# A change to a kernel

A Trainium2 kernel in raw Bass. Each change is traced through the code before it is run; then its result is given, and at the end why.

## The inputs

From the reference program:

~~~python
D_MODEL = 1024
BATCH = 1
SEQ = 256
DEPTH = 1
N_META = 16
A_HEADS = 4
A_DK = 64
A_DV = 2 * A_DK
B_HEADS = 4
B_DQ = 128
B_DC = 256
B_DV = 128
IDX_HEADS = 8
IDX_DIM = 64
IDX_TOPK_MAX = 256
REL_BUCKETS = 32
REL_MAX_DIST = 128
N_BIAS_HEADS = A_HEADS + B_HEADS
D_FF = 2816
Q_BLOCK = 128
EPS = 1e-6
A_SCALE = A_DK ** -0.5
B_SCALE = B_DC ** -0.5
IN_SIZES = (
    A_HEADS * 2 * A_DK,
    A_HEADS * 2 * A_DK,
    A_HEADS * A_DV,
    B_HEADS * B_DQ,
    B_DC,
    IDX_HEADS * IDX_DIM,
    IDX_DIM,
    IDX_HEADS,
)
N_IN = sum(IN_SIZES)
IN_SPLITS = [int(v) for v in np.cumsum(IN_SIZES)[:-1]]
D_MIX = A_HEADS * A_DV + B_HEADS * B_DV
DEPTH_2 = 2
CHUNK = 64
A_HEADS_2 = 8
A_NOPE = 64
A_ROPE = 32
A_VDIM = 64
A_QLORA = 256
A_KVLORA = 128
ROPE_THETA = 10000.0
B_DIM = 64
POOL_WINDOWS = (2, 4, 8, 16)
POOL_CH = 64
A_WIDTH = A_HEADS_2 * A_VDIM
B_WIDTH = B_HEADS * B_DIM
C_WIDTH = len(POOL_WINDOWS) * POOL_CH
D_MIX_2 = A_WIDTH + B_WIDTH + C_WIDTH
N_GROUPS = 4
def setup_inputs(seed=0):
    out = dict(first_inputs(seed))
    for name, value in second_inputs(seed + 1).items():
        if name != "x":
            out[name + "_2"] = value
    return out
def setup_inputs(seed=0):
    import zlib
    import numpy as np
    out = dict(_drawn_inputs(seed))
    spreads = {}
    factors = {'b_kv_norm': 6.527,
     'b_q_norm': 4.509,
     'ffn2_norm': 2.79,
     'norm1_g_2': 3.168,
     'q_norm_g_2': 5.958,
     'kv_norm_g_2': 3.924,
     'pool_scale_2': 3.251,
     'b_group_2': 23.12,
     'b_expert_2': 23.821,
     'final_g_2': 7.846,
     'a_q_norm': 3.691,
     'a_k_norm': 3.504,
     'a_subln': 3.77,
     'norm2_g_2': 6.884}
    for name, (base, spread) in spreads.items():
        noise = np.random.default_rng([zlib.crc32(name.encode()), seed]).standard_normal(out[name].shape)
        drawn = base * np.exp(spread * noise) if base else spread * noise
        out[name] = __import__('jax').numpy.asarray(drawn.astype(out[name].dtype))
    for name, factor in factors.items():
        out[name] = (out[name] * factor).astype(out[name].dtype)
    return out
~~~

## The kernel

This version passes the check below. Parts that the changes do not touch are left out, as marked.

~~~python
from contextlib import ExitStack
import math
import numpy as np
import concourse.bass as bass
from concourse import mybir
F32 = mybir.dt.float32
F32R = mybir.dt.float32r
I32 = mybir.dt.int32
BF16 = mybir.dt.bfloat16
ALU = mybir.AluOpType
ACT = mybir.ActivationFunctionType
AX_X = mybir.AxisListType.X
P = 128
D = 1024
KT = D // P
NMETA, SEQ = 16, 256
T1 = NMETA + SEQ
T2 = SEQ
D_FF = 2816
FT = D_FF // P
FC = FT // 2
CH = KT * 256
AH, ADK, ADV = 4, 64, 128
BH, BDC = 4, 256
IH, TOPK = 8, 64
TOKENS1 = [(0, 128), (128, 128), (256, T1 - 256)]
BLOCKS1 = [(NMETA, 128), (NMETA + 128, 128)]
BLOCKS2 = [(0, 128), (128, 128)]
MH = 8
SH = 4
# ... lines 31 to 38 left out
EPS = 1e-6
LAM0 = 0.8 - 0.6 * math.exp(0.0)
GX = 384
ROW = 512
# ... lines 43 to 46 left out
G_AQ, G_AK, G_BKV, G_BQ, G_SUB = 64, 65, 66, 68, 70
G_QN, G_KVN, G_PS = 71, 75, 77
G_LAM = 81
# ... lines 50 to 57 stand in the diff
C_COS = C_NM + 384
# ... lines 59 to 61 left out
C_BE = C_IO + CAP
# ... lines 63 to 68 stand in the diff
    return ap.broadcast_to(shape)
def constants():
    c = np.zeros((P, C_ALL), np.float32)
# ... lines 72 to 78 stand in the diff
    c[:64, C_M2 + 192:C_M2 + 256] = NEG
    q = np.arange(T2)
    c[:, C_NM:C_NM + T2] = np.where(p[:, None] < q[None, :], 0.0, NEG)
    c[:, C_NM + T2:C_NM + 384] = np.where(p[:, None] < p[None, :], 0.0, NEG)
    inv = (np.float32(10000.0) ** (-np.arange(0, 32, 2, dtype=np.float32) / np.float32(32))).astype(np.float32)
    ang = np.arange(T2, dtype=np.float32)[:, None] * inv[None, :]
    cos, sin = np.cos(ang).T, np.sin(ang).T
    cos2, sin2 = np.concatenate([cos, cos]), np.concatenate([-sin, sin])
    s = 96.0 ** -0.5
    for j, t in enumerate((cos2 * s, sin2 * s, cos2, sin2)):
        c[64:96, C_COS + j * T2:C_COS + (j + 1) * T2] = t
    for g, w in enumerate((2, 4, 8, 16)):
        r = slice(64 * (g % 2), 64 * (g % 2) + 64)
        c[r, C_IC + (g // 2) * T2:C_IC + (g // 2 + 1) * T2] = 1.0 / np.minimum(q + 1.0, w)
    c[:, C_FO:C_FO + 32] = 32 - np.arange(32)
    n = 383 - np.arange(ROW)
    nf = np.maximum(n, 1).astype(np.float32)
    large = 16 + (np.log(nf / np.float32(16)) / np.float32(math.log(8)) * np.float32(16)).astype(np.int32)
    bucket = np.where(np.maximum(n, 0) < 16, np.maximum(n, 0), np.minimum(large, 31))
    b = np.zeros((32, 2 * ROW), np.float32)
    b[:, C_OH:C_OH + ROW] = np.arange(32)[:, None] == bucket[None, :]
# ... lines 100 to 107 stand in the diff
            if name not in sems:
                sems[name] = ctx.enter_context(nc.semaphore(name))
            return sems[name]
        def sb(name, shape, dt=F32):
# ... lines 112 to 114 left out
        xn = sb("xn", [P, KT, T1])
        sq = sb("sq", [P, 10, T1])
        root = sb("root", [P, 2, T1])
        rstd = sb("rstd", [P, 2, T1])
        mixT = sb("mixT", [P, KT, T1])
        G = sb("G", [P, 8, GX])
        cst = sb("cst", [P, C_ALL])
        gn = sb("gn", [P, G_ALL])
        w_uk = sb("w_uk", [P, 4, 256])
        w_uv = sb("w_uv", [P, 4, 2, P])
# ... lines 125 to 151 left out
        at = {}
# ... lines 153 to 167 left out
        uT = carve("uT", 0, 18, T1)
        va = carve("va", at["uT"], 3, 512)
        ikT = carve("ikT", at["va"], T1)
        iw = carve("iw", at["ikT"], 3, IH)
        qlT = carve("qlT", at["iw"], 8, T1)
# ... lines 173 to 178 stand in the diff
        aT = carve("aT", at["a_sb"], 2, 384)
        gb = carve("gb", at["aT"], 2, 272)
        score = carve("score", W0, 272)
        rel = carve("rel", W0 + 272, 4, 272)
# ... lines 183 to 224 left out
        otok = carve("otok", 0, 2, D)
# ... lines 226 to 244 stand in the diff
        X_LO = [0, 4]
        used = 0
        units = 0
        MOE_AT = []
# ... lines 249 to 260 left out
        def plan_proj(per_chunk):
            nonlocal units
            for n in per_chunk:
                units += n
                freed.append(("proj_ready", units))
# ... lines 266 to 272 stand in the diff
        A_FFN2 = len(freed)
        plan_ffn(1, 2)
        A_IN2, A_OUT2 = [], []
# ... lines 276 to 285 left out
        U1, U2 = sum(PER1), sum(PER2)
        SAVED2 = U2 - 2
        slot_of, loads_of, wait_of = [], [], []
        last = [None] * NS2
        count = [0] * NS2
        turn = 0
# ... lines 292 to 321 left out
        def up_view(n):
            return chunk(n).rearrange("p (k n) -> p k n", k=KT)
# ... lines 324 to 327 left out
        def loaded(eng, n):
            eng.wait_ge(slot_sem(n), 16 * loads_of[n])
        units_all = []
# ... lines 331 to 355 left out
        def unit_m(i, h):
            q0, nq = BLOCKS2[i]
            L = q0 + nq
            b = 64 * (h % 2)
            return dict(
                maps=1, nq=nq, L=L, q0=q0, kind="m", h=h, i=i,
                score=[[(qcat[0:96, h, q0:q0 + nq], kcat[0:96, h, 0:L])]],
                bias=cst[:, C_M2 + P * (1 - i):C_M2 + 256],
                v=[lambda k, nk: vm[0:nk, k, 64 * h:64 * h + 64]], base=b, M=64,
# ... lines 365 to 370 stand in the diff
        def steps(segment, *stages):
            a, b = segment
            for s in range(a, b + max(lag for _, lag in stages)):
                for stage, lag in stages:
                    if a <= s - lag < b:
                        stage(s - lag)
        def qcols(i):
            q0, nq = BLOCKS1[i]
            return q0, nq, q0 + nq
# ... lines 380 to 395 left out
        def _(pool):
            n_chain = 0
            def link(ins):
                nonlocal n_chain
                n_chain += 1
                ins.then_inc(S("pool_chain"), 1)
                pool.wait_ge(S("pool_chain"), n_chain)
# ... lines 403 to 405 left out
            src = spread(bias_rows.rearrange("(a h) n -> a (h n)", a=1), 0, P)
            pool.dma_start(bias_skew, src).then_inc(S("bias_skew_written"), 16)
            pool.wait_ge(S("bias_skew_written"), 16)
            for h in range(8):
                src = bass.AP(bias_skew.tensor, 127 + ROW * h, [[8 * ROW - 1, P], [1, GX]])
                pool.dma_start(G[:, h, :], src).then_inc(S("G_loaded"), 16)
            for g in range(*SEG_B):
                u = units_all[g]
                pool.wait_ge(S("G_loaded"), 16 * 8)
# ... lines 415 to 422 stand in the diff
                pool.wait_ge(S("small2_loaded"), 16 * (l + 1))
# ... lines 424 to 459 left out
        def _(act):
            n_chain = 0
            def link(ins):
                nonlocal n_chain
                n_chain += 1
                ins.then_inc(S("act_chain"), 1)
                act.wait_ge(S("act_chain"), n_chain)
# ... lines 467 to 473 left out
            act.dma_start(w_uk[:], wuk).then_inc(S("wuk_loaded"), 16)
            act.dma_start(w_uv[:], wuv).then_inc(S("wuv_loaded"), 16)
            act.dma_start(sm[:], small2[0]).then_inc(S("small2_loaded"), 16)
            for d in range(KT):
                act.wait_ge(S("xT_ready"), d + 1)
                copy(hT[:, d, :], bank[d][:, 0:T1], ACT.Copy).then_inc(S("input_saved"), 1)
# ... lines 480 to 491 stand in the diff
                off, T = span[n]
                for half in range(2):
                    if n == 0:
                        act.wait_ge(S("input_saved"), 4 * (half + 1))
                    else:
                        act.wait_ge(S("residual_ready"), 8 * (n - 1) + 4 * (half + 1))
# ... lines 498 to 500 left out
                    act.wait_ge(S("gains_loaded"), 16)
# ... lines 502 to 508 stand in the diff
                copy(w_hi[:, q % 2, :], chunk((A_FFN1, A_FFN2)[f] + q), ACT.Copy).then_inc(S("w_hi_ready"), 1)
# ... lines 510 to 538 left out
            def save(u, *ops):
                act.wait_ge(S("proj_ready"), u + 1)
                for op in ops[:-1]:
                    link(op())
                ops[-1]().then_inc(S("proj_saved"), 1)
# ... lines 544 to 569 left out
            def save_o(g):
# ... lines 571 to 573 left out
                src = bank[6 + g % 2][b:b + M, 0:nq * len(u["v"])]
                if len(u["v"]) == 2:
                    src = src.rearrange("p (c n) -> p c n", c=2)
                if u["kind"] == "a":
                    link(copy(u["out"], src, ACT.Copy))
                    copy(sq[:, u["h"], P * u["i"]:P * u["i"] + nq], src, ACT.Square).then_inc(S("o_saved"), 1)
                else:
                    copy(u["out"], src, ACT.Copy).then_inc(S("o_saved"), 1)
            squares(0)
# ... lines 583 to 640 stand in the diff
                squares(3 + 2 * l)
                u = U1 + U2 * l
# ... lines 643 to 653 left out
                save(u, lambda: copy(vb.rearrange("p t n -> p (t n)"), bank[u % 8][:, :], ACT.Copy))
                u += 1
                act.wait_ge(S("pad_ready"), l + 1)
# ... lines 657 to 664 stand in the diff
                                         bank[2 * (n % 2)][0:64, :].rearrange("p (h n) -> p h n", h=2),
                                         ACT.Copy, scale=96.0 ** -0.5).then_inc(S("q_nope_saved"), 1)
# ... lines 667 to 747 left out
        def _(pe):
            mm = nc.tensor.matmul
            def token_sum(dst, lhs, tiles, T):
                for j, t in enumerate(tiles):
                    ins = mm(dst, lhs, sq[:, t, 0:T], start=(j == 0), stop=(j == len(tiles) - 1))
                return ins
# ... lines 754 to 761 left out
            def ffn(f, at, n):
# ... lines 763 to 777 left out
                for c in range(FC):
# ... lines 779 to 781 left out
                    for h in range(2):
                        for d in range(KT):
                            last = c == FC - 1 and h == 1
                            ins = split_mm(bank[d][:, 0:FW[f]], down_part(w_hi, q)[:, h, P * d:P * d + P],
                                           down_part(w_lo, q)[:, h, P * d:P * d + P], 2 * (c % 4) + h, c == 0 and h == 0, last)
                            if last:
                                ins.then_inc(S("y_ready"), 1)
                    if c < FC - 1:
                        ins.then_inc(S("down_used"), 1)
            def split_mm(dst, hi, lo, k, first, last):
                T = dst.shape[1]
# ... lines 793 to 817 stand in the diff
                    pe.wait_ge(S("rotary_read"), 2 * ((base - U1) // U2) + 1)
            def feature_unit(u, base, at, c0, T, n=None, off=0):
# ... lines 820 to 829 stand in the diff
                if g >= 2:
                    pe.wait_ge(S("scores_taken"), g - 1)
                for m in range(u["maps"]):
                    parts = u["score"][m]
                    for j, (lhs, rhs) in enumerate(parts):
                        ins = mm(bank[2 * (g % 2) + m][0:u["nq"], 0:u["L"]], lhs, rhs,
                                 start=(j == 0), stop=(j == len(parts) - 1))
                ins.then_inc(S("scores_ready"), 1)
# ... lines 838 to 847 left out
            def pv(g):
                u = units_all[g]
                pe.wait_ge(S("aT_saved"), g + 1)
                if g >= 2:
                    pe.wait_ge(S("o_saved"), g - 1)
                nq, b, M = u["nq"], u["base"], u["M"]
                kts = key_tiles(u)
                for c, v in enumerate(u["v"]):
                    for k, nk in kts:
                        ins = mm(bank[6 + g % 2][b:b + M, nq * c:nq * c + nq], v(k, nk), aT[0:nk, g % 2, nq * k:nq * k + nq],
                                 start=(k == 0), stop=(k == len(kts) - 1))
                ins.then_inc(S("o_ready"), 1)
# ... lines 860 to 869 left out
# ... lines 870 to 949 stand in the diff
                n1 = 3 + 2 * l
                norm(n1)
                base = U1 + U2 * l
# ... lines 953 to 1021 left out
                for h in range(SH):
# ... lines 1023 to 1025 left out
                    mm(bank[h][:, P:T2], ones, ln[:, h, T2:384], start=False, stop=True,
                       skip_group_check=True).then_inc(S("later_ready"), 1)
                for h in range(SH):
                    b = 64 * (h % 2)
                    pe.wait_ge(S("stick_ready"), SH * l + h + 1)
                    mm(bank[4 + h][b:b + 64, 0:T2], vb[:, 0, 64 * h:64 * h + 64], ln[:, h, 0:T2], start=True, stop=True)
                    mm(bank[4 + h][b:b + 64, P:T2], vb[:, 1, 64 * h:64 * h + 64], ln[:, h, T2:384], start=False, stop=True,
                       skip_group_check=True).then_inc(S("stick_o_ready"), 1)
                pe.wait_ge(S("pool_d_ready"), l + 1)
# ... lines 1035 to 1041 stand in the diff
                for t in range(2):
                    for k in range(KT):
                        ins = mm(bank[0][:, 36 * t:36 * t + 36], xn[:, k, P * t:P * t + P], w_rt[:, k, :],
# ... lines 1045 to 1180 left out
        def _(dve):
            n_chain = 0
            V = nc.vector
            def link(ins):
                nonlocal n_chain
                n_chain += 1
# ... lines 1187 to 1196 stand in the diff
                off, T = span[n]
# ... lines 1198 to 1239 left out
                    split_hid(f, c + 2)
# ... lines 1241 to 1249 stand in the diff
                dve.wait_ge(S("scores_ready"), g + 1)
                nq, L = u["nq"], u["L"]
                bias = u["bias"]
                if u["kind"] == "b":
                    dve.wait_ge(S("bias_ready"), g - SEG_B[0] + 1)
                    bias = gb[0:nq, g % 2, 0:L]
# ... lines 1256 to 1302 left out
            V.tensor_tensor(btab[:, :], bank[7][0:8, :], bcst[0:8, C_OM:C_OM + ROW], ALU.add).then_inc(S("bias_rows_ready"), 1)
            norm(0)
# ... lines 1305 to 1326 stand in the diff
                for h in range(IH):
                    n = IH * i + h
                    dve.wait_ge(S("relu_ready"), n + 1)
                    prev = cst[0:nq, C_CM + 2 * P - q0:C_CM + 2 * P - q0 + L] if h == 0 else s
                    V.scalar_tensor_tensor(s, rel[0:nq, n % 4, 0:L], iw[0:nq, i, h:h + 1], prev, ALU.mult, ALU.add
                                           ).then_inc(S("score_added"), 1)
                    dve.wait_ge(S("score_added"), n + 1)
                for r in range(TOPK // 8):
                    link(V.max(top8[0:nq, :], s))
# ... lines 1336 to 1348 stand in the diff
            residual(2, 2, 0.5)
            for l in range(LAYERS):
                norm(3 + 2 * l)
                base = U1 + U2 * l
# ... lines 1353 to 1534 left out
def _pad_cols(w, n):
    return np.concatenate([w, np.zeros((w.shape[0], n - w.shape[1]), w.dtype)], axis=1)
def _pairs(a, b):
    return np.stack([a, b], axis=1).reshape(-1, P, CH)
def _layout(i):
    col = lambda v: np.ascontiguousarray(v.reshape(-1, P).T)
    parts = []
    for f in ("ffn1", "ffn2"):
# ... lines 1543 to 1549 stand in the diff
        w = i["w_in_2"][l]
        w = np.concatenate([w[:, 0:256], _pad_cols(w[:, 256:416], 256), w[:, 416:1440]], axis=1)
        stream += [_chunks(w), _row_chunks(i["w_out_2"][l])]
# ... lines 1553 to 1556 left out
        stream.append(np.concatenate([gu, d], axis=1).reshape(QUADS * QCH, P, CH))
# ... lines 1558 to 1572 left out
    rows = [i[f"a_lambda_{k}"][0] for k in ("q1", "k1", "q2", "k2")]
    for l in range(LAYERS):
        rows += [i["b_group_2"][l], i["b_expert_2"][l]]
    gains = [col(v) for v in norms] + [twice(i["a_q_norm"][0]), twice(i["a_k_norm"][0]), col(i["b_kv_norm"][0]),
                                       col(i["b_q_norm"][0]), col(i["a_subln"][0])]
    gains += [col(i["q_norm_g_2"][l]) for l in range(LAYERS)] + [col(i["kv_norm_g_2"][l]) for l in range(LAYERS)]
# ... lines 1579 to 1589 stand in the diff
        "wuv": i["b_w_uv"][0].reshape(4, 2, P, P).transpose(2, 0, 1, 3),
        "small2": np.stack(small2),
    }
def kernel(**inputs):
# ... lines 1594 to 1597 left out
    for name, a in _layout({k: np.asarray(v) for k, v in inputs.items()}).items():
        a = np.ascontiguousarray(a)
        arrays[f"in_{name}"] = a
        args.append(nc.dram_tensor(f"in_{name}", a.shape, mybir.dt.from_np(a.dtype), kind="ExternalInput").ap())
# ... lines 1602 to 1605 left out
~~~

## The check

Each version is built for the chip and then run in the instruction-level simulator with its race detector on. The run must end, and the outputs must be finite and agree with the reference within bounds. A version can fail by a data race, a semaphore race, a deadlock, NaN or inf, wrong values, a read of memory that it has not written, or a refusal by the build. The simulator fills memory that was never written with NaN and refuses most reads of bytes that still belong to an earlier tile.

## Change 1, to the kernel above

~~~diff
--- before.py
+++ after.py
@@ -50,8 +50,9 @@
 G_RB = G_LAM + 4 * ADK
 G_EPS = G_RB + LAYERS * 36
 EPS_AT = {1024: 0, 64: 1, 256: 2, 128: 3}
-G_ALL = G_EPS + len(EPS_AT)
-C_ID, C_ONE, C_BD, C_UP = 0, 128, 256, 384
+G_EPSH = G_EPS + len(EPS_AT)
+G_ALL = G_EPSH + 1
+C_ID, C_ONE, C_PICK, C_UP = 0, 128, 256, 384
 C_CM = 512
 C_M2 = C_CM + GX
 C_NM = C_M2 + 256
@@ -63,6 +64,8 @@
 C_ALL = C_BE + P
 C_OH = 0
 C_OM = ROW
+SPREADS = 8
+ROW_Q, ROW_C = 32, 36
 def spread(ap, axis, n):
     shape = list(ap.shape)
     shape[axis] = n
@@ -72,7 +75,9 @@
     p = np.arange(P)
     c[:, C_ID:C_ID + P] = np.eye(P)
     c[:, C_ONE:C_ONE + P] = 1.0
-    c[:, C_BD:C_BD + P] = (p[:, None] // 64) == (p[None, :] // 64)
+    c[0:64, C_PICK + 30] = 1.0
+    c[64:128, C_PICK + 31] = 1.0
+    c[:, C_PICK + 62 + 31] = 1.0
     c[:, C_UP:C_UP + P] = p[:, None] >= p[None, :]
     x = np.arange(GX)
     c[:, C_CM:C_CM + GX] = np.where(p[:, None] + 256 - x[None, :] >= 0, 0.0, NEG)
@@ -100,8 +105,15 @@
     b[:, C_OM:C_OM + ROW] = np.where(n >= 0, 0.0, NEG)
     c[:, C_IO:C_IO + CAP] = np.arange(CAP)
     c[:, C_BE:C_BE + P] = p[:, None] < p[None, :]
-    return c, b
-def build(nc, stream, gains, consts, bias_consts, x_tok, rel_bias, wuk, wuv, small2, out):
+    r = np.zeros((64, SPREADS, P), np.float32)
+    for t in range(8):
+        r[2 * t, t, 0:64] = 1.0
+        r[2 * t + 1, t, 64:128] = 1.0
+    r[ROW_C, BH, :] = 1.0
+    for h in range(BH):
+        r[ROW_Q + h, h, :] = 1.0
+    return c, b, r.reshape(64, SPREADS * P)
+def build(nc, stream, gains, consts, bias_consts, row_consts, x_tok, rel_bias, wuk, wuv, small2, out):
     with ExitStack() as ctx:
         sems = {}
         def S(name):
@@ -173,6 +185,7 @@
         ctok = carve("ctok", at["qlT"], 3, BDC)
         selb = carve("selb", at["ctok"], 3, T1)
         olT = carve("olT", at["selb"], 8, T1)
+        ql_sq = olT
         W0 = at["olT"]
         s_sb = carve("s_sb", W0, 2, 2, 272)
         a_sb = carve("a_sb", at["s_sb"], 2, 272)
@@ -226,19 +239,25 @@
         mix_flat = mixT.rearrange("p a b -> p (a b)")
         btab = mix_flat[0:8, 0:ROW]
         bcst = mix_flat[0:32, ROW:3 * ROW]
+        row_mat = mix_flat[0:64, 4 * T1:4 * T1 + SPREADS * P]
         assert AR - 3 * CH >= at["posm"]
         flat = lambda v: v.rearrange("p a b -> p (a b)")[:, 0:CH]
         slot_at = [ring[:, j, :] for j in range(NS)]
         slot_at += [flat(G), flat(mixT), flat(sq)] + [arena[:, AR - (j + 1) * CH:AR - j * CH] for j in range(3)]
         bank = [ctx.enter_context(nc.psum_tensor(f"bank{i}", [P, 512], F32)) for i in range(8)]
+        def y_half(d):
+            return bank[d // 2][:, T2 * (d % 2):T2 * (d % 2) + T2]
         bias_rows = nc.dram_tensor("bias_rows", (8, ROW), F32).ap()
         bias_skew = nc.dram_tensor("bias_skew", (P, 8 * ROW), F32).ap()
         comb_dram = nc.dram_tensor("comb_dram", (LAYERS, NE, T2), F32).ap()
         ident, ones = cst[:, C_ID:C_ID + P], cst[:, C_ONE:C_ONE + P]
-        bd64, upper = cst[:, C_BD:C_BD + P], cst[:, C_UP:C_UP + P]
+        upper = cst[:, C_UP:C_UP + P]
+        def pick_halves(t):
+            return cst[:, C_PICK + 30 - 2 * t:C_PICK + 62 - 2 * t]
+        def pick_all(row):
+            return cst[:, C_PICK + 62 + 31 - row:C_PICK + 62 + 63 - row]
         def gain(c):
             return gn[:, c:c + 1]
-        TOK1 = [(NMETA, T2)] * 4 + [(0, T1)] * 4 + [(NMETA, T2)] * 4 + [(0, T1)] * 2 + [(NMETA, T2)] * 4
         span = [(0, T1)] * 2 + [(NMETA, T2)] * 6
         freed = []
         used_at = [0, 0]
@@ -266,7 +285,7 @@
         A_FFN1 = len(freed)
         plan_ffn(0, 0)
         A_IN1 = len(freed)
-        PER1 = [2, 2, 2, 2, 3, 3, 2, 2, 2, 2, 2, 2]
+        PER1 = [2, 2, 2, 2, 2, 2, 2, 2, 2, 2, 5, 0]
         plan_proj(PER1)
         A_OUT1 = len(freed)
         plan_down(1, 4)
@@ -365,6 +384,10 @@
                 out=mixT[b:b + 64, h // 2, q0:q0 + nq])
         SEG_A = seg([unit_a(i, h) for i in range(2) for h in range(AH)])
         SEG_B = seg([unit_b(i, h) for i in range(2) for h in range(BH)])
+        SEG_1 = (SEG_A[0], SEG_B[1])
+        SUBLN = SEG_B[0] + 1
+        HEADS_ROOT, SUBLN_ROOT = 3, 4
+        SPREAD_USED = [2, 4, 6, 8, 10] + [11 + n for n in range(2 * AH)]
         SEG_M = [seg([unit_m(i, h) for i in range(2) for h in range(MH)]) for l in range(LAYERS)]
         def key_tiles(u):
             return [(k, min(P, u["L"] - P * k)) for k in range((u["L"] + P - 1) // P)]
@@ -415,8 +438,6 @@
                 pool.wait_ge(S("selected"), u["i"] + 1)
                 if g - SEG_B[0] >= 2:
                     pool.wait_ge(S("scores_taken"), g - 1)
-                else:
-                    pool.wait_ge(S("subln_done"), AH)
                 nc.gpsimd.tensor_tensor(gb[0:u["nq"], g % 2, 0:u["L"]], block_bias(4 + u["h"], u["i"], u["nq"], u["L"]),
                                         selb[0:u["nq"], u["i"], 0:u["L"]], ALU.add).then_inc(S("bias_ready"), 1)
             for l in range(LAYERS):
@@ -480,12 +501,13 @@
             act.wait_ge(S("lam_sums_ready"), 1)
             copy(lamb[:, 2:4], lamb[:, 0:2], ACT.Exp).then_inc(S("lam_exp_ready"), 1)
             n_root = 0
-            def take_root(src, width, ready, v):
+            def take_root(src, eps, ready, v, r0=0):
                 nonlocal n_root
                 act.wait_ge(S(ready), v)
                 if n_root >= 2:
                     act.wait_ge(S("root_used"), n_root - 1)
-                nc.scalar.activation(root[:, n_root % 2, 0:src.shape[1]], src, ACT.Sqrt, bias=gain(G_EPS + EPS_AT[width])
+                r1 = r0 + src.shape[0]
+                nc.scalar.activation(root[r0:r1, n_root % 2, 0:src.shape[1]], src, ACT.Sqrt, bias=gn[r0:r1, eps:eps + 1]
                                      ).then_inc(S("root_ready"), 1)
                 n_root += 1
             def squares(n):
@@ -502,7 +524,7 @@
                 if n in (0, 2):
                     split_w(n // 2, 0)
                     split_w(n // 2, 1)
-                take_root(bank[0][:, 0:T], D, "sumsq_ready", n + 1)
+                take_root(bank[0][:, 0:T], G_EPS + EPS_AT[D], "sumsq_ready", n + 1)
             def split_w(f, q):
                 loaded(act, (A_FFN1, A_FFN2)[f] + q)
                 part_free(act, f, q)
@@ -583,58 +605,58 @@
             ffn(0)
             squares(1)
             act.wait_ge(S("bias_rows_written"), 16)
-            u = 0
-            for t in range(8):
-                off, T = TOK1[t]
-                save(u, lambda: copy(uT[:, t, off:T1], bank[u % 8][:, 0:T], ACT.Copy),
-                     lambda: copy(sq[:, t, 0:T], bank[u % 8][:, 0:T], ACT.Square))
-                u += 1
-            for c in range(2):
-                for t, (q0, nq) in enumerate(TOKENS1):
-                    save(u, lambda: copy(va[0:nq, t, 256 * c:256 * c + 256], bank[u % 8][0:nq, 0:256], ACT.Copy))
-                    u += 1
+            act.dma_start(row_mat, row_consts).then_inc(S("rows_loaded"), 16)
+            def relu(n):
+                q0, nq, L = qcols(n // IH)
+                act.wait_ge(S("dots_ready"), n + 1)
+                if n >= 4:
+                    act.wait_ge(S("score_added"), n - 3)
+                nc.scalar.activation(rel[0:nq, n % 4, 0:L], bank[4 + n % 2][0:nq, 0:L], ACT.Relu, scale=0.125
+                                     ).then_inc(S("relu_ready"), 1)
+            def save_latent(t):
+                act.wait_ge(S("qlat_ready"), t + 1)
+                link(copy(qlT[:, t, NMETA:T1], bank[4 + t % 2][:, 0:T2], ACT.Copy))
+                copy(ql_sq[:, t, 0:T2], bank[4 + t % 2][:, 0:T2], ACT.Square).then_inc(S("qlat_saved"), 1)
             for t in range(4):
-                save(u, lambda: copy(uT[:, 8 + t, NMETA:T1], bank[u % 8][:, 0:T2], ACT.Copy))
-                u += 1
+                save(t, lambda: copy(uT[:, 14 + t, NMETA:T1], bank[t % 4][:, 0:T2], ACT.Copy))
+            save(4, lambda: copy(ikT[:, :], bank[0][:, 0:T1], ACT.Copy))
+            save(5, lambda: nc.scalar.activation(iw[:, 0:2, :], bank[1][:, 0:16].rearrange("p (t n) -> p t n", t=2),
+                                                 ACT.Copy, scale=IH ** -0.5))
             for t in range(2):
-                save(u, lambda: copy(uT[:, 12 + t, :], bank[u % 8][:, 0:T1], ACT.Copy),
-                     lambda: copy(sq[:, 8 + t, :], bank[u % 8][:, 0:T1], ACT.Square))
-                u += 1
+                save(6 + t, lambda: copy(uT[:, 12 + t, :], bank[2 + t][:, 0:T1], ACT.Copy),
+                     lambda: copy(sq[:, 8 + t, :], bank[2 + t][:, 0:T1], ACT.Square))
+                for h in range(4):
+                    relu(4 * t + h)
             for t in range(4):
-                save(u, lambda: copy(uT[:, 14 + t, NMETA:T1], bank[u % 8][:, 0:T2], ACT.Copy))
-                u += 1
-            save(u, lambda: copy(ikT[:, :], bank[u % 8][:, 0:T1], ACT.Copy))
-            u += 1
-            iwb = bank[u % 8][:, 0:16].rearrange("p (t n) -> p t n", t=2)
-            save(u, lambda: nc.scalar.activation(iw[:, 0:2, :], iwb, ACT.Copy, scale=IH ** -0.5))
-            for t in range(8):
-                take_root(bank[t][:, 0:TOK1[t][1]], ADK, "norm1_psum", t + 1)
-            take_root(bank[0][:, 0:T1], BDC, "normc_psum", 1)
-            for t in range(8):
-                act.wait_ge(S("qlat_ready"), t + 1)
-                link(copy(qlT[:, t, NMETA:T1], bank[t][:, 0:T2], ACT.Copy))
-                copy(sq[:, t, 0:T2], bank[t][:, 0:T2], ACT.Square).then_inc(S("qlat_saved"), 1)
-            for h in range(BH):
-                take_root(bank[h][:, 0:T2], BDC, "normq_psum", h + 1)
-            for t, (q0, nq) in enumerate(TOKENS1):
-                act.wait_ge(S("ctok_ready"), t + 1)
-                copy(ctok[0:nq, t, :], bank[4 + t][0:nq, 0:BDC], ACT.Copy).then_inc(S("ctok_saved"), 1)
-            for i in range(2):
-                q0, nq, L = qcols(i)
-                for h in range(IH):
-                    n = IH * i + h
-                    act.wait_ge(S("dots_ready"), n + 1)
-                    if n >= 4:
-                        act.wait_ge(S("score_added"), n - 3)
-                    nc.scalar.activation(rel[0:nq, n % 4, 0:L], bank[n % 4][0:nq, 0:L], ACT.Relu, scale=0.125
-                                         ).then_inc(S("relu_ready"), 1)
-            steps(SEG_A, (save_T, 2), (save_o, 3), (exps, 0))
-            for h in range(AH):
-                take_root(bank[h][:, 0:T2], ADV, "subln_psum", h + 1)
-            steps(SEG_B, (save_T, 2), (save_o, 3), (exps, 0))
+                save(8 + t, lambda: copy(uT[:, 8 + t, NMETA:T1], bank[t][:, 0:T2], ACT.Copy))
+                if t >= 2:
+                    for h in range(4):
+                        relu(4 * t + h)
+            for t in range(4):
+                save(12 + t, lambda: copy(uT[:, t, NMETA:T1], bank[t][:, 0:T2], ACT.Copy),
+                     lambda: copy(sq[:, t, 0:T2], bank[t][:, 0:T2], ACT.Square))
+                for j in range(2):
+                    save_latent(2 * t + j)
+            for t in range(4):
+                save(16 + t, lambda: copy(uT[:, 4 + t, :], bank[t][:, 0:T1], ACT.Copy),
+                     lambda: copy(sq[:, 4 + t, :], bank[t][:, 0:T1], ACT.Square))
+            save(20, lambda: copy(va[:, 0, 0:256], bank[0][:, 0:256], ACT.Copy))
+            take_root(bank[7][0:64, 0:T1], G_EPSH, "head_sums", 1)
+            save(21, lambda: copy(va[:, 1, 0:256], bank[1][:, 0:256], ACT.Copy))
+            save(22, lambda: copy(va[:, 0, 256:512], bank[2][:, 0:256], ACT.Copy))
+            save(23, lambda: copy(va[:, 1, 256:512], bank[3][:, 0:256], ACT.Copy))
+            save(24, lambda: copy(va[0:16, 2, 0:256], bank[0][0:16, 0:256], ACT.Copy),
+                 lambda: copy(va[0:16, 2, 256:512], bank[0][32:48, 0:256], ACT.Copy))
+            act.wait_ge(S("ctok_ready"), 1)
+            link(copy(ctok[:, 0:2, :], bank[6].rearrange("p (t n) -> p t n", t=2), ACT.Copy))
+            copy(ctok[0:16, 2, :], bank[7][0:16, 0:BDC], ACT.Copy).then_inc(S("ctok_saved"), 1)
+            def subln_root(g):
+                if g == SUBLN:
+                    take_root(bank[1][32:64, 0:T2], G_EPS + EPS_AT[ADV], "head_sums", 2, r0=32)
+            steps(SEG_1, (save_T, 2), (save_o, 3), (exps, 0), (subln_root, 3))
             for h in range(BH):
                 act.wait_ge(S("ob_ready"), h + 1)
-                copy(mixT[:, 4 + h, 0:T2], bank[h][:, 0:T2], ACT.Copy).then_inc(S("ob_saved"), 1)
+                copy(mixT[:, 4 + h, 0:T2], bank[4 + h][:, 0:T2], ACT.Copy).then_inc(S("ob_saved"), 1)
             squares(2)
             ffn(1)
             for l in range(LAYERS):
@@ -657,8 +679,8 @@
                 for t in range(2):
                     save(u, lambda: copy(upad[:, t, 16:272], v(u), ACT.Copy))
                     u += 1
-                take_root(bank[0][:, 0:T2], 256, "norm_lat_psum", 2 * l + 1)
-                take_root(bank[1][:, 0:T2], 128, "norm_lat_psum", 2 * l + 2)
+                take_root(bank[0][:, 0:T2], G_EPS + EPS_AT[256], "norm_lat_psum", 2 * l + 1)
+                take_root(bank[1][:, 0:T2], G_EPS + EPS_AT[128], "norm_lat_psum", 2 * l + 2)
                 for n in range(4):
                     act.wait_ge(S("q_up_ready"), 4 * l + n + 1)
                     nc.scalar.activation(qcat[0:64, 2 * n:2 * n + 2, :],
@@ -793,25 +815,26 @@
                 mm(dst, hi, r_hi[:, k, 0:T], start=first, stop=False)
                 mm(dst, hi, r_lo[:, k, 0:T], start=False, stop=False)
                 return mm(dst, lo, r_hi[:, k, 0:T], start=False, stop=last)
-            def down(at, chunks, rhs, T, ready):
-                for name, v in ready:
-                    pe.wait_ge(S(name), v)
+            def down(at, chunks, rhs, ready):
                 for c in range(chunks):
                     loaded(pe, at + c)
                     w = down_view(at + c)
                     for f in range(2):
+                        for name, v in ready(2 * c + f):
+                            pe.wait_ge(S(name), v)
                         for d in range(KT):
                             first, last = c == 0 and f == 0, c == chunks - 1 and f == 1
-                            ins = mm(bank[d][:, 0:T], w[:, f, P * d:P * d + P], rhs[:, 2 * c + f, 0:T],
-                                     start=first, stop=last)
+                            ins = mm(y_half(d), w[:, f, P * d:P * d + P], rhs[:, 2 * c + f, 0:T2],
+                                     start=first and d % 2 == 0, stop=last, skip_group_check=True)
                             if last:
                                 ins.then_inc(S("y_ready"), 1)
                     if c < chunks - 1:
                         ins.then_inc(S("down_used"), 1)
             def bank_free(u, base):
                 held = u - base - 8
-                if held >= 0 and base < U1:
-                    pe.wait_ge(S("proj_saved"), held + 1)
+                if base < U1:
+                    if u >= 4:
+                        pe.wait_ge(S("proj_saved"), u - 3)
                 elif 0 <= held < 3:
                     pe.wait_ge(S("proj_saved"), U1 + SAVED2 * ((base - U1) // U2) + held + 1)
                 elif held == 3:
@@ -820,10 +843,11 @@
                 bank_free(u, base)
                 w = up_view(at)
                 loaded(pe, at)
+                b = u % 4 if base < U1 else u % 8
                 for k in range(KT):
                     if n is not None:
                         pe.wait_ge(S("xn_ready"), KT * n + k + 1)
-                    ins = mm(bank[u % 8][:, 0:T], w[:, k, c0:c0 + P], xn[:, k, off:off + T], start=(k == 0), stop=(k == KT - 1))
+                    ins = mm(bank[b][:, 0:T], w[:, k, c0:c0 + P], xn[:, k, off:off + T], start=(k == 0), stop=(k == KT - 1))
                 ins.then_inc(S("proj_ready"), 1)
             def scores(g):
                 u = units_all[g]
@@ -870,80 +894,142 @@
             pe.wait_ge(S("bias_rows_ready"), 1)
             ffn(0, A_FFN1, 0)
             norm(1)
-            u = 0
-            for t in range(8):
-                feature_unit(u, 0, A_IN1 + t // 2, P * (t % 2), TOK1[t][1], n=1 if t == 0 else None, off=TOK1[t][0])
-                u += 1
-            for c in range(2):
-                at_ = A_IN1 + 4 + c
-                for t, (q0, nq) in enumerate(TOKENS1):
-                    bank_free(u, 0)
-                    loaded(pe, at_)
-                    for k in range(KT):
-                        ins = mm(bank[u % 8][0:nq, 0:256], xn[:, k, q0:q0 + nq], up_view(at_)[:, k, :],
-                                 start=(k == 0), stop=(k == KT - 1))
-                    ins.then_inc(S("proj_ready"), 1)
-                    u += 1
-            for t in range(10):
-                feature_unit(u, 0, A_IN1 + 6 + t // 2, P * (t % 2), TOK1[8 + t][1], off=TOK1[8 + t][0])
-                u += 1
-            w = up_view(A_IN1 + 11)
-            loaded(pe, A_IN1 + 11)
-            bank_free(u, 0)
-            for half in range(2):
+            def dots(n):
+                i, h = n // IH, n % IH
+                q0, nq, L = qcols(i)
+                b = 64 * (h % 2)
+                if n >= 2:
+                    pe.wait_ge(S("relu_ready"), n - 1)
+                mm(bank[4 + n % 2][0:nq, 0:L], uT[b:b + 64, 14 + h // 2, q0:q0 + nq], ikT[b:b + 64, 0:L],
+                   start=True, stop=True).then_inc(S("dots_ready"), 1)
+            def latent(t):
+                if t >= 2:
+                    pe.wait_ge(S("qlat_saved"), t - 1)
+                mm(bank[4 + t % 2][:, 0:T2], w_uk[:, t // 2, P * (t % 2):P * (t % 2) + P], uT[:, 8 + t // 2, NMETA:T1],
+                   start=True, stop=True).then_inc(S("qlat_ready"), 1)
+            def latent_sum(t):
+                return mm(bank[7][32:64, 0:T2], pick_all(t // 2), ql_sq[:, t, 0:T2], start=False, stop=(t == 7),
+                          skip_group_check=True)
+            def head_sum(t):
+                T = T2 if t < 4 else T1
+                return mm(bank[7][0:32, 0:T], pick_halves(t), sq[:, t, 0:T], start=(t == 0), stop=(t == 7),
+                          skip_group_check=True)
+            def spread_row(n, mat, rows, T):
+                if n >= 2:
+                    pe.wait_ge(S("spread_used"), SPREAD_USED[n - 2])
+                mm(bank[4 + n % 2][:, 0:T], row_mat[rows:rows + 32, P * mat:P * mat + P], rstd[rows:rows + 32, 0, 0:T],
+                   start=True, stop=True).then_inc(S("spread_ready"), 1)
+            at_in = A_IN1
+            for t in range(4):
+                feature_unit(t, 0, at_in + t // 2, P * (t % 2), T2, n=1 if t == 0 else None, off=NMETA)
+            at_in = A_IN1 + 2
+            feature_unit(4, 0, at_in, 0, T1)
+            bank_free(5, 0)
+            for t, (q0, nq) in enumerate(BLOCKS1):
                 for k in range(KT):
-                    ins = mm(bank[u % 8][64 * half:64 * half + 64, 0:T1], w[:, k, 0:64], xn[:, k, :],
+                    ins = mm(bank[1][0:nq, 8 * t:8 * t + 8], xn[:, k, q0:q0 + nq], up_view(at_in)[:, k, P:P + 8],
                              start=(k == 0), stop=(k == KT - 1))
             ins.then_inc(S("proj_ready"), 1)
-            u += 1
-            bank_free(u, 0)
-            for t, (q0, nq) in enumerate(BLOCKS1):
+            for t in range(2):
+                feature_unit(6 + t, 0, A_IN1 + 3, P * t, T1)
+                if t == 0:
+                    pe.wait_ge(S("proj_saved"), 6)
+                for h in range(4):
+                    dots(4 * t + h)
+            for t in range(4):
+                feature_unit(8 + t, 0, A_IN1 + 4 + t // 2, P * (t % 2), T2, off=NMETA)
+                if t >= 2:
+                    for h in range(4):
+                        dots(4 * t + h)
+            pe.wait_ge(S("wuk_loaded"), 16)
+            pe.wait_ge(S("relu_ready"), 2 * IH)
+            pe.wait_ge(S("proj_saved"), 8)
+            for t in range(2):
+                mm(bank[7][32:64, 0:T1], pick_all(ROW_C - 32), sq[:, 8 + t, :], start=(t == 0), stop=False,
+                   skip_group_check=True)
+            for t in range(4):
+                feature_unit(12 + t, 0, A_IN1 + 6 + t // 2, P * (t % 2), T2, off=NMETA)
+                pe.wait_ge(S("proj_saved"), 12)
+                for j in range(2):
+                    latent(2 * t + j)
+            for t in range(4):
+                feature_unit(16 + t, 0, A_IN1 + 8 + t // 2, P * (t % 2), T1)
+                pe.wait_ge(S("proj_saved"), 16)
+                head_sum(t)
+                pe.wait_ge(S("qlat_saved"), 2 * t + 2)
+                for j in range(2):
+                    latent_sum(2 * t + j)
+            def value_unit(u, c, t):
+                q0, nq = TOKENS1[t]
+                bank_free(u, 0)
+                loaded(pe, A_IN1 + 10 + c)
                 for k in range(KT):
-                    ins = mm(bank[u % 8][0:nq, 8 * t:8 * t + 8], xn[:, k, q0:q0 + nq], w[:, k, 64:72],
+                    ins = mm(bank[u % 4][:, 0:256], xn[:, k, q0:q0 + nq], up_view(A_IN1 + 10 + c)[:, k, :],
+                             start=(k == 0), stop=(k == KT - 1))
+                ins.then_inc(S("proj_ready"), 1)
+            value_unit(20, 0, 0)
+            pe.wait_ge(S("proj_saved"), 20)
+            for t in range(4):
+                ins = head_sum(4 + t)
+            ins.then_inc(S("head_sums"), 1)
+            value_unit(21, 0, 1)
+            value_unit(22, 1, 0)
+            pe.wait_ge(S("rows_loaded"), 16)
+            pe.wait_ge(S("root_used"), HEADS_ROOT)
+            spread_row(0, BH, 32, T1)
+            spread_row(1, 0, ROW_Q, T2)
+            value_unit(23, 1, 1)
+            for h in range(1, BH):
+                spread_row(1 + h, h, ROW_Q, T2)
+            bank_free(24, 0)
+            q0, nq = TOKENS1[2]
+            for k in range(KT):
+                for c in range(2):
+                    ins = mm(bank[0][32 * c:32 * c + nq, 0:256], xn[:, k, q0:q0 + nq], up_view(A_IN1 + 10 + c)[:, k, :],
                              start=(k == 0), stop=(k == KT - 1))
             ins.then_inc(S("proj_ready"), 1)
+            for h in range(AH):
+                spread_row(5 + 2 * h, 4 + h, 0, T1)
+                spread_row(6 + 2 * h, h, 0, T2)
+            pe.wait_ge(S("spread_used"), SPREAD_USED[0])
+            for t, (q0, nq) in enumerate(TOKENS1):
+                dst = bank[6][:, 256 * t:256 * t + 256] if t < 2 else bank[7][0:nq, 0:256]
+                for c in range(2):
+                    ins = nc.tensor.transpose(dst[:, P * c:P * c + P], uT[:, 12 + c, q0:q0 + nq], ident)
+            ins.then_inc(S("ctok_ready"), 1)
             pe.wait_ge(S("proj_saved"), U1)
-            for t in range(8):
-                mm(bank[t][:, 0:TOK1[t][1]], bd64, sq[:, t, 0:TOK1[t][1]], start=True, stop=True).then_inc(S("norm1_psum"), 1)
-            pe.wait_ge(S("norm1_done"), 1)
-            token_sum(bank[0][:, 0:T1], ones, (8, 9), T1).then_inc(S("normc_psum"), 1)
-            pe.wait_ge(S("wuk_loaded"), 16)
-            pe.wait_ge(S("normc_done"), 2)
-            pe.wait_ge(S("norm1_done"), 8)
-            for t in range(8):
-                mm(bank[t][:, 0:T2], w_uk[:, t // 2, P * (t % 2):P * (t % 2) + P], uT[:, 8 + t // 2, NMETA:T1],
-                   start=True, stop=True).then_inc(S("qlat_ready"), 1)
-            pe.wait_ge(S("qlat_saved"), 8)
-            for h in range(BH):
-                token_sum(bank[h][:, 0:T2], ones, (2 * h, 2 * h + 1), T2).then_inc(S("normq_psum"), 1)
-            for t, (q0, nq) in enumerate(TOKENS1):
-                for c in range(2):
-                    ins = nc.tensor.transpose(bank[4 + t][0:nq, P * c:P * c + P], uT[:, 12 + c, q0:q0 + nq], ident)
-                ins.then_inc(S("ctok_ready"), 1)
-            pe.wait_ge(S("normq_done"), 8)
-            for i in range(2):
-                q0, nq, L = qcols(i)
-                for h in range(IH):
-                    n, b = IH * i + h, 64 * (h % 2)
-                    if n >= 4:
-                        pe.wait_ge(S("relu_ready"), n - 3)
-                    mm(bank[n % 4][0:nq, 0:L], uT[b:b + 64, 14 + h // 2, q0:q0 + nq], ikT[b:b + 64, 0:L],
-                       start=True, stop=True).then_inc(S("dots_ready"), 1)
-            pe.wait_ge(S("relu_ready"), 2 * IH)
-            pe.wait_ge(S("ctok_saved"), 3)
-            steps(SEG_A, (scores, 0), (turn, 2), (pv, 3))
-            pe.wait_ge(S("o_saved"), SEG_A[1])
-            for h in range(AH):
-                mm(bank[h][:, 0:T2], ones, sq[:, h, 0:T2], start=True, stop=True).then_inc(S("subln_psum"), 1)
-            pe.wait_ge(S("subln_done"), AH)
-            steps(SEG_B, (scores, 0), (turn, 2), (pv, 3))
+            pe.wait_ge(S("spread_used"), SPREAD_USED[4])
+            def scores_1(g):
+                u = units_all[g]
+                if g < AH:
+                    pe.wait_ge(S("spread_used"), SPREAD_USED[6 + 2 * g])
+                scores(g)
+            def pv_1(g):
+                if g == SEG_B[0]:
+                    pe.wait_ge(S("ctok_saved"), 1)
+                pv(g)
+            def subln(g):
+                if g == SUBLN:
+                    pe.wait_ge(S("o_saved"), SEG_A[1])
+                    pe.wait_ge(S("scores_taken"), SEG_A[1])
+                    for h in range(AH):
+                        ins = mm(bank[1][32:64, 0:T2], pick_all(h), sq[:, h, 0:T2], start=(h == 0), stop=(h == AH - 1))
+                    ins.then_inc(S("head_sums"), 1)
+                if g == SUBLN + 2:
+                    pe.wait_ge(S("root_used"), SUBLN_ROOT)
+                    for h in range(AH):
+                        if h >= 2:
+                            pe.wait_ge(S("subln_done"), h - 1)
+                        mm(bank[1 + 2 * (h % 2)][:, 0:T2], row_mat[32:64, P * h:P * h + P], rstd[32:64, 0, 0:T2], start=True, stop=True
+                           ).then_inc(S("subln_psum"), 1)
+            steps(SEG_1, (scores_1, 0), (turn, 2), (pv_1, 3), (subln, 3))
             pe.wait_ge(S("o_saved"), SEG_B[1])
             pe.wait_ge(S("wuv_loaded"), 16)
             for h in range(BH):
                 for c in range(2):
-                    ins = mm(bank[h][:, 0:T2], w_uv[:, h, c, :], olT[:, 2 * h + c, 0:T2], start=(c == 0), stop=(c == 1))
+                    ins = mm(bank[4 + h][:, 0:T2], w_uv[:, h, c, :], olT[:, 2 * h + c, 0:T2], start=(c == 0), stop=(c == 1))
                 ins.then_inc(S("ob_ready"), 1)
-            down(A_OUT1, 4, mixT, T2, [("ob_saved", BH), ("subln_done", AH)])
+            down(A_OUT1, 4, mixT, lambda k: [("subln_done", AH)] if k == 0 else [("ob_saved", k - 3)] if k >= 4 else [])
             norm(2)
             ffn(1, A_FFN2, 2)
             for l in range(LAYERS):
@@ -1035,7 +1121,8 @@
                 for t in range(2):
                     ins = mm(bank[0][:, T2 * t:T2 * t + T2], w_pool[:, t, :], pd[:, t, :], start=True, stop=True)
                 ins.then_inc(S("pool_y_ready"), 1)
-                down(A_OUT2[l], 4, mixT, T2, [("stick_saved", SH * (l + 1)), ("pool_saved", 2 * (l + 1))])
+                down(A_OUT2[l], 4, mixT,
+                     lambda k: [("stick_saved", SH * (l + 1)), ("pool_saved", 2 * (l + 1))] if k == 0 else [])
                 n2 = 4 + 2 * l
                 norm(n2)
                 pe.wait_ge(S("xn_ready"), KT * (n2 + 1))
@@ -1187,10 +1274,10 @@
                 ins.then_inc(S("dve_chain"), 1)
                 dve.wait_ge(S("dve_chain"), n_chain)
             n_root = 0
-            def inv_rms(dst, T=T1):
+            def inv_rms(dst, T=T1, r0=0, r1=P):
                 nonlocal n_root
                 dve.wait_ge(S("root_ready"), n_root + 1)
-                V.reciprocal(dst, root[:, n_root % 2, 0:T]).then_inc(S("root_used"), 1)
+                V.reciprocal(dst, root[r0:r1, n_root % 2, 0:T]).then_inc(S("root_used"), 1)
                 n_root += 1
                 dve.wait_ge(S("root_used"), n_root)
             def norm(n):
@@ -1241,9 +1328,10 @@
             def residual(k, r, factor):
                 off, T = span[r]
                 for d in range(KT):
-                    dve.wait_ge(S("y_ready"), 8 * k + d + 1)
+                    halves = k not in (0, 2)
+                    dve.wait_ge(S("y_ready"), 8 * k + (2 * (d // 2) + 2 if halves else d + 1))
                     h = hT[:, d, 0 if T == T1 else off:T1]
-                    V.scalar_tensor_tensor(h, bank[d][:, 0:T], factor, h, ALU.mult, ALU.add
+                    V.scalar_tensor_tensor(h, y_half(d) if halves else bank[d][:, 0:T], factor, h, ALU.mult, ALU.add
                                            ).then_inc(S("residual_ready"), 1)
             def maxes(g):
                 u = units_all[g]
@@ -1305,22 +1393,6 @@
             ffn(0)
             residual(0, 0, 0.5)
             norm(1)
-            for t in range(8):
-                off, T = TOK1[t]
-                inv_rms(rstd[:, t % 2, 0:T], T)
-                V.scalar_tensor_tensor(uT[:, t, off:T1], uT[:, t, off:T1], gain(G_AQ if t < 4 else G_AK), rstd[:, t % 2, 0:T],
-                                       ALU.mult, ALU.mult).then_inc(S("norm1_done"), 1)
-            dve.wait_ge(S("norm1_done"), 8)
-            inv_rms(rstd[:, 0, :])
-            for t in range(2):
-                V.scalar_tensor_tensor(uT[:, 12 + t, :], uT[:, 12 + t, :], gain(G_BKV + t), rstd[:, 0, :],
-                                       ALU.mult, ALU.mult).then_inc(S("normc_done"), 1)
-            for h in range(BH):
-                inv_rms(rstd[:, (h + 1) % 2, 0:T2], T2)
-                for t in range(2):
-                    V.scalar_tensor_tensor(qlT[:, 2 * h + t, NMETA:T1], qlT[:, 2 * h + t, NMETA:T1], gain(G_BQ + t),
-                                           rstd[:, (h + 1) % 2, 0:T2], ALU.mult, ALU.mult).then_inc(S("normq_done"), 1)
-            dve.wait_ge(S("normq_done"), 8)
             for i in range(2):
                 q0, nq, L = qcols(i)
                 s = score[0:nq, 0:L]
@@ -1336,13 +1408,31 @@
                     link(V.match_replace(s, top8[0:nq, :], s, TAKEN))
                 V.tensor_scalar(selb[0:nq, i, 0:L], s, 0.5 * TAKEN, NEG, ALU.is_gt, ALU.mult).then_inc(S("selected"), 1)
                 dve.wait_ge(S("selected"), i + 1)
+            inv_rms(rstd[0:64, 0, :], T1, 0, 64)
+            def apply_spread(n, dst, g, T):
+                dve.wait_ge(S("spread_ready"), n + 1)
+                V.scalar_tensor_tensor(dst, dst, gain(g), bank[4 + n % 2][:, 0:T], ALU.mult, ALU.mult
+                                       ).then_inc(S("spread_used"), 1)
+            for t in range(2):
+                apply_spread(0, uT[:, 12 + t, :], G_BKV + t, T1)
+            for h in range(BH):
+                for t in range(2):
+                    apply_spread(1 + h, qlT[:, 2 * h + t, NMETA:T1], G_BQ + t, T2)
+            for h in range(AH):
+                apply_spread(5 + 2 * h, uT[:, 4 + h, :], G_AK, T1)
+                apply_spread(6 + 2 * h, uT[:, h, NMETA:T1], G_AQ, T2)
+            def subln_inverse(g):
+                if g == SUBLN:
+                    inv_rms(rstd[32:64, 0, 0:T2], T2, 32, 64)
+            def subln_scale(g):
+                if g == SUBLN + 2:
+                    for h in range(AH):
+                        dve.wait_ge(S("subln_psum"), h + 1)
+                        V.scalar_tensor_tensor(mixT[:, h, 0:T2], mixT[:, h, 0:T2], gain(G_SUB),
+                                               bank[1 + 2 * (h % 2)][:, 0:T2], ALU.mult, ALU.mult
+                                               ).then_inc(S("subln_done"), 1)
             dve.wait_ge(S("G_loaded"), 16 * 8)
-            steps(SEG_A, (weights, 2), (maxes, 0))
-            for h in range(AH):
-                inv_rms(rstd[:, h % 2, 0:T2], T2)
-                V.scalar_tensor_tensor(mixT[:, h, 0:T2], mixT[:, h, 0:T2], gain(G_SUB), rstd[:, h % 2, 0:T2],
-                                       ALU.mult, ALU.mult).then_inc(S("subln_done"), 1)
-            steps(SEG_B, (weights, 2), (maxes, 0))
+            steps(SEG_1, (weights, 2), (maxes, 0), (subln_inverse, 4), (subln_scale, 4))
             residual(1, 2, 1.0)
             norm(2)
             ffn(1)
@@ -1543,7 +1633,9 @@
         gu = _pairs(_chunks(i[f + "_w_gate"][0]), _chunks(i[f + "_w_up"][0]))
         parts.append([gu, _row_chunks(i[f + "_w_down"][0])])
     w_in = i["w_in"][0]
-    first_in = np.concatenate([w_in[:, 0:2816], _pad_cols(w_in[:, 2816:2888], 256)], axis=1)
+    key = w_in[:, 2816:2880]
+    first_in = np.concatenate([w_in[:, 2304:2816], _pad_cols(np.concatenate([key, key, w_in[:, 2880:2888]], axis=1), 256),
+                               w_in[:, 2048:2304], w_in[:, 1536:2048], w_in[:, 0:1536]], axis=1)
     stream = parts[0] + [_chunks(first_in), _row_chunks(i["w_out"][0])] + parts[1]
     small2 = []
     for l in range(LAYERS):
@@ -1579,11 +1671,17 @@
     gains += [col(i["pool_scale_2"][l]) for l in range(LAYERS)]
     gains.append(np.broadcast_to(np.concatenate(rows)[None], (P, 4 * ADK + LAYERS * 36)))
     gains.append(np.broadcast_to(np.array([w * EPS for w in EPS_AT], np.float32), (P, len(EPS_AT))))
+    eps = np.ones((P, 1), np.float32)
+    eps[0:16] = ADK * EPS
+    eps[ROW_C] = BDC * EPS
+    eps[ROW_Q:ROW_Q + BH] = BDC * EPS
+    gains.append(eps)
     return {
         "stream": np.concatenate(stream),
         "gains": np.concatenate(gains, axis=1),
         "consts": constants()[0],
         "bias_consts": constants()[1],
+        "row_consts": constants()[2],
         "x_tok": np.concatenate([i["meta_tokens"], i["x"][0]]),
         "rel_bias": i["rel_bias"],
         "wuk": i["b_w_uk"][0].transpose(1, 0, 2),
~~~

### Trace

1. Diff inventory, in order.
- Constants: adds `G_EPSH`, a pick matrix in `cst`, and `row_consts` [64, 1024].
- Views: `ql_sq = olT`, `row_mat` in mixT flat columns 1088:2112, `y_half` (two 256-column halves per bank).
- Plan: PER1 now sums to 25. Adds `SEG_1`, `SUBLN`, `SPREAD_USED`.
- Pool: drops the `subln_done` wait before the first gb writes.
- ACT: `take_root` gains a partition range, the projection saves are reordered, relu and latent saves are interleaved, and `subln_root` is added.
- PE: `down` by halves, projections in banks 0-3, dots/latents/spreads in 4-5, sums in bank 7, ctok in 6-7, one merged attention loop with `subln`.
- DVE: `apply_spread`, `subln_inverse`, `subln_scale`, residual by halves.
- Host: columns of `first_in` reordered, eps column appended.

2. Picks. Ones stand at offsets 30, 31 and 93. `pick_halves(7)` covers 16:48, so its ones fall in columns 14 and 15. `pick_all(4)` covers 89:121, with its one in column 4. Matrix 4 holds row 36 in rows 32:64 and rows 8, 9 in rows 0:32. These match `spread_row(0, BH, 32, T1)` and the key heads' `4 + h`.

3. `row_mat` overlaps bcst (512:1536). ACT waits `bias_rows_written` before its DMA, and the DVE add that reads bcst precedes `bias_rows_ready`. The last column is 2112 of 2176. mixT tiles 4-7 are written only after `ob_ready`, which PE raises behind its last `row_mat` read. No overlap of live data.

4. Weight order: indexer queries are chunks 0-1, duplicated key plus 8 weights chunk 2, latent chunk 3, B queries 4-5, A queries 6-7, A keys 8-9, values 10-11. That totals 3072 columns = 12 chunks. Units 0 to 24 make 25, as do the saves. Unit 24 reads chunks 10 and 11, and both are freed at `proj_ready` 25.

5. Projection banks: unit u uses u % 4 and waits `proj_saved` u - 3. Unit 4 waits 1, unit 12 waits 9, unit 24 waits 21. Each wait covers the previous tenant. Dots 0-3 wait `proj_saved` 6, so ikT and iw exist. Dots n waits relu n - 1, two back on the same bank. ACT's relu 12 waits `score_added` 9, which DVE reaches after the first top-k without needing ACT beyond relu 8.

6. Bank 7 flags. Quadrant 1 starts with the latent pick over 272 columns, then `latent_sum` adds over 256. Quadrant 0 starts at `head_sum(0)` over 256. Do columns 256:272 accumulate stale data at `head_sum(4)`? The Trainium skill's PSUM page says a first matmul clears the bits over the whole 2 KiB bank for the quadrants written, so these columns overwrite. Unit 24's two interleaved groups lie in different quadrants (rows 0:16, 32:48), which that page calls independent.

7. Roots. norm(0) and norm(1) take two, so the heads root is number 3, matching `HEADS_ROOT`. PE waits `root_used` 3; DVE waits `root_ready` 3; ACT raises it after `head_sums` 1, which PE raised before. No cycle here. Spreads: n = 2 waits 2, n = 6 waits 10, n = 7 waits 11, n = 12 waits `SPREAD_USED[10]` = 16, which covers the same bank's reader. The `apply_spread` calls follow the same order. Each has one PSUM tensor input, which is legal.

8. Ctok transposes wait `spread_used` 2, so both latent tiles are scaled, and `root_used` 3 frees bank 7. `pv_1(8)` waits `ctok_saved` 1. Closed.

9. `down` halves: d even starts, d odd writes on cleared bits. DVE waits 8k + 2, 8k + 4 and so on, when both halves of a bank are finished. Banks 1 and 3 are released by `subln_done` 4, and banks 4-7 hold the ob results. Whether a left-out residual call passes another k cannot be seen.

10. Merged loop. `units_all` has 8 A units and 8 B units, so `SEG_1` = (0, 16) and `SUBLN` = 9. `steps` calls stage(s - lag) in listed order within each s.
- s = 0: PE `scores_1(0)`, DVE `maxes(0)`.
- s = 12: PE `scores(12)`, `turn(10)`, `pv(9)`, `subln(9)`. The last waits `o_saved` 8 and `scores_taken` 8, both met, writes bank 1 and raises `head_sums` to 2. B units use one map, hence banks 0 and 2, so bank 1 is free. ACT then takes root 4.
- s = 13: DVE `weights(11)`, `maxes(13)`, then `subln_inverse(9)` raises `root_used` to 4. PE's `scores(13)` precedes anything that needs this. Closed.

11. Next, s = 14 on PE: `scores(14)` brings `scores_ready` to 15, then `turn(12)`, `pv(11)`, `subln(11)`. Since 11 = SUBLN + 2, PE waits `root_used` 4, then issues h = 0 to bank 1 and h = 1 to bank 3. At h = 2 it meets `pe.wait_ge(S("subln_done"), h - 1)`, value 1.

12. Can DVE raise `subln_done` to 1 from there? `subln_scale` has lag 4, so g = 11 comes at s = 15, behind `weights(13)` and `maxes(15)` in the tuple `(weights, 2), (maxes, 0), (subln_inverse, 4), (subln_scale, 4)`. Unit 15 is inside (0, 16), so `maxes(15)` executes `dve.wait_ge(S("scores_ready"), g + 1)`, value 16.

13. The sixteenth `scores_ready` comes only from PE's `scores_1(15)` at s = 15, behind the blocked `subln(11)`. The only printed increment of `subln_done` is in `subln_scale`, and it previously belonged to the removed DVE block. Thus PE holds at `subln_done` ≥ 1 with 0, and DVE holds at `scores_ready` ≥ 16 with 15. Each queue is in program order, so no schedule escapes.

14. Remaining places. Pool's dropped wait: gb begins past aT and clears score and rel, and for g ≥ 10 `scores_taken` g - 1 protects the slot. The eps column lies at `G_EPSH`, as appended.

15. Weighing: flags, banks and spread counts hold in the printed lines. The cycle between PE's `subln(11)` at h = 2 and DVE's `maxes(15)` is certain and depends on no timing. The forecast is a deadlock near the end of the merged attention loop, before any output is written.

Verdict before the run: it deadlocks (chance of passing: 4 in 100).

### Result

The version deadlocked.

~~~text
DeadlockException: Deadlock detected!
simulate(): machine quiescent with 25 timeline(s) still parked — deadlock:
  Core 0: PE waits for DVE, DVE waits for PE.
  The program has branches, so an instruction said to be still to come may never run.
  Core 0: PE is stuck at I-4639 (Matmult, kernel.py:1023): subln_done (Sem229) is 0 and must be >= 1. DVE I-15190 (TensorScalarPtr, kernel.py:1431) would add 1, but comes 4 instructions after I-15185, where DVE is stuck; 3 more instructions would add to it.
  Core 0: DVE is stuck at I-15185 (EventSemaphore, just before kernel.
~~~

## Trying a fix

Steps 11 to 13 found this: PE's Matmult at `subln_done` 0 is h = 2 of `subln(11)`, and DVE's stuck EventSemaphore fits `maxes(15)`, though that line is cut. `subln_scale` must run in PE's pass, s = 14; its lag alone delays it.

~~~diff
--- before.py
+++ after.py
@@ -1433,5 +1433,5 @@
                                                ).then_inc(S("subln_done"), 1)
             dve.wait_ge(S("G_loaded"), 16 * 8)
-            steps(SEG_1, (weights, 2), (maxes, 0), (subln_inverse, 4), (subln_scale, 4))
+            steps(SEG_1, (weights, 2), (maxes, 0), (subln_inverse, 4), (subln_scale, 3))
             residual(1, 2, 1.0)
             norm(2)
~~~

At s = 14 DVE now needs only fifteen `scores_ready`, which PE raises before `subln(11)`; the scaling then releases h = 2 and h = 3. `subln_inverse` still runs at s = 13, ahead of it. No count or buffer changes. The remaining risk lies in what the deadlock hid: the halves in `residual`, whose later calls are not printed, and layer projection banks shifted by `U1` falling from 26 to 25. A pass is more likely than not. Chance of passing: 77 in 100.

The patched version passed the check.

The run confirms that moving `subln_scale` from lag 4 to lag 3 removes the deadlock and that no second fault fails the check; the patched version was not run on a chip. It cures the fault. "`subln_scale` must run in PE's pass" and "its lag alone delays it" are too strong: at lag 4 it could stand before `maxes` in DVE's tuple, or PE could issue h = 2 and h = 3 at `g == SUBLN + 3`, after `scores_1(15)`.

## Why change 1 failed

The deciding rule is that each engine executes its waits in program order, so an increment placed behind a wait on the other engine's next trip cannot release that engine in this trip.

Before the change, the sub-norm stood between two separate loops. PE issued its four sums without waiting between them, and DVE scaled after the last `maxes` of `SEG_A`, so no score of `SEG_B` was owed.

The cycle does not depend on timing, so a chip would hang too (not run).

The trace in hindsight. Steps 11 to 13 decided it, and the recount and the run agree with them. Step 9's doubt about left-out residual calls stays unread in the code, but the patched version keeps that function and passes the simulator. Steps 10 and 11 assume progress through `turn`, `weights` and `save_o`, whose bodies are partly or wholly left out. The message fits, since PE got as far as h = 2 of `subln(11)`.

To carry over. When a wait between two engines is put inside a software-pipelined loop, write out both engines' stage order for that trip with their lags. Check that the awaited increment does not stand behind a wait for something that the waiting engine raises only after its own wait, in that trip or a later one.
